# A change to a kernel

A Trainium2 kernel in raw Bass for eight cores. Each change is traced through the code before it is run; then its result is given, and at the end why.

## The inputs

From the reference program:

~~~python
D_MODEL = 2048
BATCH = 1
SEQ = 512
DEPTH = 1
CHUNK = 64
QBLK = 128
N_MIXERS = 3
EPS = 1e-6
MLA_HEADS = 16
MLA_Q_LORA = 512
MLA_KV_LORA = 512
MLA_NOPE = 128
MLA_ROPE = 64
MLA_V = 128
ROPE_THETA = 10000.0
CONV_WIDTH = 3
SSM_D_INNER = 2 * D_MODEL
SSM_HEAD_DIM = 64
SSM_HEADS = SSM_D_INNER // SSM_HEAD_DIM
SSM_GROUPS = 8
SSM_STATE = 128
SSM_CONV = 4
SSM_CONV_DIM = SSM_D_INNER + 2 * SSM_GROUPS * SSM_STATE
SSM_IN_DIM = 2 * SSM_D_INNER + 2 * SSM_GROUPS * SSM_STATE + SSM_HEADS
MLP_HIDDEN = 4 * D_MODEL
N_MLA_LAYERS = len(range(0, DEPTH, N_MIXERS))
N_CONV_LAYERS = len(range(1, DEPTH, N_MIXERS))
N_SSM_LAYERS = len(range(2, DEPTH, N_MIXERS))
kernel_name = "hybrid_mla_shortconv_ssd_trunk"
~~~

The reference program's inputs, by name, type and shape, before any split over the cores:

~~~text
x: float32 [1, 512, 2048]
c: float32 [1, 2048]
positions: int32 [1, 512]
ada_w: float32 [1, 2, 2048, 6144]
ada_b: float32 [1, 2, 6144]
norm_pre: float32 [1, 2, 2048]
norm_post: float32 [1, 2, 2048]
mla_w_down: float32 [1, 2048, 1088]
mla_q_norm: float32 [1, 512]
mla_w_uq: float32 [1, 512, 3072]
mla_kv_norm: float32 [1, 512]
mla_w_ukv: float32 [1, 512, 4096]
mla_w_o: float32 [1, 2048, 2048]
conv_w_in: float32 [0, 2048, 6144]
conv_w: float32 [0, 3, 2048]
conv_w_out: float32 [0, 2048, 2048]
ssm_w_in: float32 [0, 2048, 10304]
ssm_conv_w: float32 [0, 4, 6144]
ssm_conv_b: float32 [0, 6144]
ssm_dt_bias: float32 [0, 64]
ssm_a_log: float32 [0, 64]
ssm_d: float32 [0, 64]
ssm_norm: float32 [0, 4096]
ssm_w_out: float32 [0, 4096, 2048]
mlp_up: float32 [1, 2048, 8192]
mlp_down: float32 [1, 8192, 2048]
~~~

## The kernel

This version passes the check below. Parts that the changes do not touch are left out, as marked.

~~~python
from contextlib import ExitStack
import numpy as np
import concourse.bass as bass
from concourse import mybir
F32 = mybir.dt.float32
F32R = mybir.dt.float32r
I32 = mybir.dt.int32
ALU = mybir.AluOpType
ACT = mybir.ActivationFunctionType
AX_X = mybir.AxisListType.X
P = 128
CORES = 8
D = 2048
KT = D // P
TOK = 512
OWN = TOK // CORES
TT = TOK // P
LORA = 512
LT = LORA // P
HEADS = 16
PAIRS = HEADS // 2
NOPE, ROPE, VDIM = 128, 64, 128
HIDDEN = 4 * D
CH = 512
CHUNKS = HIDDEN // CH
SCALE = float(NOPE + ROPE) ** -0.5
EPS = 1e-6
MASKED = -1.0e30
UNIT = 2048
ACCS = 12
ACC_UNITS = 8
ADA_UNITS = ACCS * ACC_UNITS
GATE1, SHIFT2, SCALE2, GATE2 = (32, 48, 64, 80)
C_BIAS = 0
C_C = C_BIAS + 8 * ACCS
C_PRE = C_C + KT
C_POST = C_PRE + 2 * KT
C_QN = C_POST + 2 * KT
C_FREQ = C_QN + LT
N_PC = C_FREQ + 1
RAW = 14
SPLIT = 3
def mlp_steps():
    steps = [("up", 0)]
    for c in range(1, CHUNKS - 1):
        steps += [("up", c)] + [("dn", c - 1)] * (c < CHUNKS - 2)
    return steps + [("up", CHUNKS - 1)] + [("dn", c) for c in range(CHUNKS - 3, CHUNKS)]
STEPS = mlp_steps()
TURN_IN = {STEPS[s + 1]: c for s, (kind, c) in enumerate(STEPS) if kind == "up" and c}
PARTS_IN = {STEPS[s + 2 if c else 1]: c for s, (kind, c) in enumerate(STEPS) if kind == "up"}
def ada_after(kind, c):
    return 2 if (kind, c) == STEPS[0] or kind == "dn" and c < 7 else 0
def stream_order():
    order, ada = [], iter(range(ADA_UNITS))
    def fill(n):
        order.extend(("ada", next(ada)) for _ in range(n))
    def weights(kind, a, b, every=0):
        for n, i in enumerate(range(a, b)):
            order.append((kind, i))
            if every and n % every == every - 1:
                fill(1)
    for j in range(4):
        fill(7 if j == 3 else 8)
        if j == 0:
            order.append(("rope", 0))
# ... lines 66 to 86 left out
def is_split(x):
    kind, i = x
    return kind == "up" and i % 4 != 2 or kind == "dn" and i != 4 * CHUNKS - 5
ORDER = stream_order()
AT = {x: n for n, x in enumerate(ORDER)}
NUMBER = {x: n for n, x in enumerate(x for x in ORDER if x[0] not in ("ada", "rope"))}
SPLITS = [x for x in ORDER if is_split(x)]
PART = {x: n for n, x in enumerate(SPLITS)}
QUARTERED = SPLITS[-4:]
def trunk(nc, xt, x_own, pos, mask, params, kv_gain, units, out):
    ctx = ExitStack()
    def sb(name, shape, dt=F32):
        return ctx.enter_context(nc.sbuf_tensor(name, shape, dt))
    def sem(name):
        return ctx.enter_context(nc.semaphore(name))
    raw = sb("raw", [P, RAW, UNIT])
    feat = sb("feat", [P, KT, TOK])
    with ExitStack() as attention:
        def early_sb(name, shape):
            return attention.enter_context(nc.sbuf_tensor(name, shape, F32))
        latent = early_sb("latent", [P, 2 * UNIT])
        work_q = early_sb("work_q", [P, 2 * UNIT])
        work_p = early_sb("work_p", [P, 2 * UNIT])
        heads = early_sb("heads", [P, UNIT])
    split = sb("split", [P, SPLIT, 2, UNIT], F32R)
    h2_parts = sb("h2_parts", [P, UNIT], F32R)
    small = sb("small", [P, 1024], F32R)
    cq_t = sb("cq_t", [P, LT, 2, OWN])
    kr = sb("kr", [P, TOK])
    acc = sb("acc", [P, 2, 1024])
    wide = sb("wide", [P, 512])
    mask_u = sb("mask_u", [P, P], F32R)
    ident = sb("ident", [P, P])
    ones = sb("ones", [P, P])
    two_eye = sb("two_eye", [P, OWN])
    pcol = sb("pcol", [P, N_PC])
    vec = sb("vec", [P, 8 * ACCS])
    gain = sb("gain", [P, 2, KT])
    gcol = sb("gcol", [P, KT])
    csil = sb("csil", [P, 2, KT])
    stat = sb("stat", [P, 64])
    ps = ctx.enter_context(nc.psum_tensor("ps", [P, 8, 512], F32))
    ckv, ckv_t = (latent[:, i * UNIT:(i + 1) * UNIT].rearrange("p (k n) -> p k n", k=4) for i in (0, 1))
    w_rope = work_p[:, 0:UNIT].rearrange("p (k m) -> p k m", k=KT)
    p_t = work_p[:].rearrange("p (k m) -> p k m", k=TT)
    qp = work_q[:].rearrange("p (k m) -> p k m", k=LT)
    early = work_q[:]
    trig = early[:, 0:1024].rearrange("p (i t) -> p i t", i=2)
    kv_row = early[:, 1024:1536]
    ang, turns, part = (early[:, 2048 + 512 * i:2560 + 512 * i] for i in range(3))
    pos_row, pos_f = early[0:1, 1536:2048], early[0:1, 3072:3584]
    mask_row = early[0:1, 3584:4096]
    qn = heads[:, 0:1024].rearrange("p (h q) -> p h q", h=HEADS)
    q_rows = heads[:, 0:1024]
    qr = heads[:, 1024:2048].rearrange("p (a m) -> p a m", a=PAIRS)
    h2 = h2_parts[:].rearrange("p (k i q) -> p k i q", k=KT, i=2)
    h2_st = h2_parts[:].rearrange("p (k m) -> p k m", k=KT)
    mask_v = small[:, 0:512]
    cq_mv = cq_t[:].rearrange("p k i q -> p k (i q)")
    hid = small[:].rearrange("p (b k i q) -> p b k i q", b=2, k=4, i=2)
    hid_st = small[:].rearrange("p (b k m) -> p b k m", b=2, k=4)
    area = [feat[:, 4 * i:4 * i + 4, :].rearrange("p k t -> p (k t)") for i in range(4)]
    res, gate = (area[i][0:OWN, :] for i in (1, 3))
    y, lower = area[0][0:OWN, :], area[2][0:OWN, :]
    cq_rows, cq_scrap = area[2][0:OWN, 0:512], area[2][0:OWN, 512:1024]
    q_cos, q_sin = area[2][:, 1024:1536], area[2][:, 1536:2048]
    key_cos, key_sin = area[3][:, 0:512], area[3][:, 512:1024]
    prob = area[2][:, 0:1024].rearrange("p (b n) -> p b n", b=2)
    x2n = area[2][0:OWN, :]
    h2_f = area[0][:, 0:1024].rearrange("p (k q) -> p k q", k=KT)
    up_rows = area[2][:, 0:1024].rearrange("p (b n) -> p b n", b=2)
    relu = area[2][:, 1024:1536].rearrange("p (b n) -> p b n", b=2)
    square = area[2][:, 1536:2048].rearrange("p (b k q) -> p b k q", b=2, k=4)
    sq_ring = acc[:, 1, :].rearrange("p (b t) -> p b t", b=2)
    blocks = [slice(n * 512, (n + 1) * 512) for n in range(4)]
    def parts_of(x):
        slot = PART[x] % SPLIT
        return split[:, slot, 0, :], split[:, slot, 1, :]
    def tiled(v, n):
        return v.rearrange("p (k n) -> p k n", k=n)
    par_full, kv_full, pos_full, mask_full, own_full = (sem(n) for n in ("par_full", "kv_full", "pos_full", "mask_full", "own_full"))
    x_full = [sem(f"x_full{i}") for i in range(4)]
    raw_full = [sem(f"raw_full{s}") for s in range(RAW)]
    piece_full = {(x, n): sem(f"piece_full{x[1]}_{n}") for x in QUARTERED for n in range(4)}
    piece_hi, piece_lo = sem("piece_hi"), sem("piece_lo")
    hi_done, lo_done, unit_used, rope_out = sem("hi_done"), sem("lo_done"), sem("unit_used"), sem("rope_out")
    consts, ones_done, dve_own = sem("consts"), sem("ones_done"), sem("dve_own")
    c_exp, ada_step, col_ps, col_done = sem("c_exp"), sem("ada_step"), sem("col_ps"), sem("col_done")
    sq_done, sq_ps, rms_sd, rms_inv, xn_done = (sem(n) for n in ("sq_done", "sq_ps", "rms_sd", "rms_inv", "xn_done"))
    h_mod, h_used, ang_done, trig_done, mask_done = (sem(n) for n in ("h_mod", "h_used", "ang_done", "trig_done", "mask_done"))
    cq_sq, cq_sd, cq_inv, cq_out, cqt_ps, cq_done = (sem(n) for n in ("cq_sq", "cq_sd", "cq_inv", "cq_out", "cqt_ps", "cq_done"))
    kv_sq, kv_sd, kv_mul, kvt_ps, kvt_out = (sem(n) for n in ("kv_sq", "kv_sd", "kv_mul", "kvt_ps", "kvt_out"))
    pos_cast, row_ps, pos_used, kv_out = sem("pos_cast"), sem("row_ps"), sem("pos_used"), sem("kv_out")
    kr_done, heads_out, rot_read, qr_done = sem("kr_done"), sem("heads_out"), sem("rot_read"), sem("qr_done")
    qp_ps, qp_out = sem("qp_ps"), sem("qp_out")
    s_ps, nbias, s_exp, p_norm, pt_ps, pt_out = (sem(n) for n in ("s_ps", "nbias", "s_exp", "p_norm", "pt_ps", "pt_out"))
    o_ps, o_out, ao_out = sem("o_ps"), sem("o_out"), sem("ao_out")
    diag_done, gate_ps, gate_out = sem("diag_done"), sem("gate_ps"), sem("gate_out")
    mix_ps, dn_ps, low_out, y_add = sem("mix_ps"), sem("dn_ps"), sem("low_out"), sem("y_add")
    y_sq, y_sum, y_sd, y_gate, y_gate_pool, res_done = (sem(n) for n in ("y_sq", "y_sum", "y_sd", "y_gate", "y_gate_pool", "res_done"))
    r_sq, r_sum, r_sd, xn2_done, h2_ps, h2_mod, h2_hi, h2_lo = (sem(n) for n in (
        "r_sq", "r_sum", "r_sd", "xn2_done", "h2_ps", "h2_mod", "h2_hi", "h2_lo"))
    up_out, ut_ps, relu_done, sqr_done, hid_hi, hid_lo = (sem(n) for n in (
        "up_out", "ut_ps", "relu_done", "sqr_done", "hid_hi", "hid_lo"))
    out_done, out_put = sem("out_done"), sem("out_put")
    def filled(eng, x):
        u = AT[x]
        eng.wait_ge(raw_full[u % RAW], 16 * (u // RAW + 1))
        return raw[:, u % RAW, :]
    def used(eng, x):
        eng.wait_ge(unit_used, NUMBER[x] + 1)
    def read(eng, x):
        if x[0] == "ada":
            eng.wait_ge(ada_step, 2 * x[1] + 2)
        elif x[0] == "rope":
            eng.wait_ge(rope_out, 2)
        elif is_split(x):
            eng.wait_ge(lo_done, PART[x] + 1)
        else:
            used(eng, x)
    eps_col = stat[:, 63:64]
    def free_bank(c):
        return 2 + (c - 1) % 2
    def sum_bank(a):
        return 6 if a < 10 else free_bank(GATE2_SUMS + a - 10)
    def gate_bank(n, q):
        return free_bank(GATE2_ROWS + q) if n else 4
    block = ctx.enter_context(nc.Block())
    @block.sync
    def _(sp):
        sp.dma_start(pcol[:], params).then_inc(par_full, 16)
        for u, x in enumerate(ORDER):
            if u >= RAW:
                read(sp, ORDER[u - RAW])
            src = units[x[0]][x[1]]
            if x not in QUARTERED:
                sp.dma_start(raw[:, u % RAW, 0:src.shape[1]], src).then_inc(raw_full[u % RAW], 16)
            else:
                for n in range(4):
                    sp.dma_start(raw[:, u % RAW, blocks[n]], src[:, blocks[n]]).then_inc(piece_full[x, n], 16)
            if u < 4:
                sp.dma_start(feat[:, 4 * u:4 * u + 4, :], xt[:, 4 * u:4 * u + 4, :]).then_inc(x_full[u], 16)
        for n in range(4):
            sp.wait_ge(out_done, n + 1)
            sp.dma_start(out[:, blocks[n]], y[:, blocks[n]]).then_inc(out_put, 16)
        sp.wait_ge(out_put, 16 * 4)
    @block.gpsimd
    def _(pool):
        G = nc.gpsimd
        G.memset(ident[:], 0.0).then_inc(consts, 1)
        G.memset(two_eye[:], 0.0).then_inc(consts, 1)
        G.memset(mask_u[:].bitcast(F32), 0.0).then_inc(consts, 1)
        G.memset(qr, 0.0).then_inc(consts, 1)
        G.memset(mask_v.bitcast(F32), 0.0).then_inc(consts, 1)
        pool.wait_ge(consts, 5)
        G.affine_select(out=ident[:], in_=ident[:], compare_op=ALU.not_equal, fill=1.0, base=0,
                        pattern=[[-1, P]], channel_multiplier=1).then_inc(consts, 1)
        G.affine_select(out=two_eye[:], in_=two_eye[:], compare_op=ALU.not_equal, fill=1.0, base=0,
                        pattern=[[-1, OWN]], channel_multiplier=1).then_inc(consts, 1)
        pool.wait_ge(consts, 7)
        G.affine_select(out=two_eye[:], in_=two_eye[:], compare_op=ALU.not_equal, fill=1.0, base=-OWN,
                        pattern=[[-1, OWN]], channel_multiplier=1).then_inc(consts, 1)
        G.memset(mask_u[0:1, :].bitcast(F32), 1.0).then_inc(consts, 1)
        pool.wait_ge(rms_inv, 1)
        for k in range(KT):
            G.tensor_tensor(feat[:, k, :], feat[:, k, :], wide[:], ALU.mult).then_inc(xn_done, 1)
        for n in (0, 1):
            pool.wait_ge(gate_out, 8)
            pool.wait_ge(y_add, n + 1)
            G.tensor_tensor(lower[:, blocks[n]], y[:, blocks[n]], gate[:, blocks[n]], ALU.mult).then_inc(y_gate_pool, 1)
    @block.scalar
    def _(act):
        A = nc.scalar.activation
        act.dma_start(pos_row.bitcast(I32), pos).then_inc(pos_full, 16)
        act.dma_start(kv_row[0:1, :], kv_gain).then_inc(kv_full, 16)
        act.dma_start(mask_row, mask).then_inc(mask_full, 16)
        act.wait_ge(par_full, 16)
        A(csil[:, 1, :], pcol[:, C_C:C_C + KT], ACT.Exp, scale=-1.0).then_inc(c_exp, 1)
        act.wait_ge(row_ps, 2)
        A(kv_row, ps[:, 1, :], ACT.Copy).then_inc(kv_out, 1)
        for k in range(KT):
            if k % 4 == 0:
                act.wait_ge(x_full[k // 4], 16)
            if k >= 2:
                act.wait_ge(sq_ps, k - 1)
            A(sq_ring[:, k % 2, :], feat[:, k, :], ACT.Square).then_inc(sq_done, 1)
        act.wait_ge(sq_ps, KT)
        A(wide[:], ps[:, 7, :], ACT.Sqrt, bias=eps_col, scale=1.0 / D).then_inc(rms_sd, 1)
        src = filled(act, ("rope", 0))[:, 0:1024].rearrange("p (k a e) -> p k a e", k=KT, a=2)
        for d in (0, 1):
            A(w_rope.rearrange("p k (a d e) -> p k a d e", a=2, d=2)[:, :, :, d, :], src, ACT.Copy).then_inc(rope_out, 1)
        act.wait_ge(mask_full, 16)
        act.wait_ge(consts, 9)
        A(mask_v[0:1, :], mask_row, ACT.Copy).then_inc(mask_done, 1)
        for j in range(4):
            for k in range(4 * j, 4 * j + 4):
                act.wait_ge(xn_done, k + 1)
                act.wait_ge(col_done, j + 1)
                A(feat[:, k, :], feat[:, k, :], ACT.Identity, scale=gain[:, 0, k:k + 1],
                  bias=vec[:, 8 * j + k % 4:8 * j + k % 4 + 1]).then_inc(h_mod, 1)
            if j == 2:
                act.wait_ge(ang_done, 1)
                for i in (0, 1):
                    A(trig[:, i, :], trig[:, i, :], ACT.Sin).then_inc(trig_done, 1)
        used(act, ("cq", 3))
        A(cq_scrap, ps[0:OWN, 5, :], ACT.Square, accum_out=stat[0:OWN, 40:41]).then_inc(cq_sq, 1)
        act.wait_ge(cq_sq, 1)
        A(stat[0:OWN, 41:42], stat[0:OWN, 40:41], ACT.Sqrt, bias=eps_col[0:OWN], scale=1.0 / LORA).then_inc(cq_sd, 1)
        act.wait_ge(cq_inv, 1)
        A(cq_rows, ps[0:OWN, 5, :], ACT.Copy, scale=stat[0:OWN, 42:43]).then_inc(cq_out, 1)
        used(act, ("ckv", 3))
        for t in range(TT):
            A(ckv_t[:, t, :], ps[:, t, :], ACT.Square, accum_out=stat[:, t:t + 1]).then_inc(kv_sq, 1)
        act.wait_ge(kv_sq, TT)
        A(stat[:, 4:8], stat[:, 0:4], ACT.Sqrt, bias=eps_col, scale=1.0 / LORA).then_inc(kv_sd, 1)
        act.wait_ge(h_used, KT)
        act.dma_start(res, x_own).then_inc(own_full, 16)
        def four_heads(bank):
            return ps[:, bank, :].rearrange("p (h i q) -> p h i q", h=4, i=2)
        for i in range(4):
            used(act, ("uq", i))
            A(qn[:, 4 * i:4 * i + 4, :], four_heads((5, 7)[i % 2])[:, :, 0, :], ACT.Copy).then_inc(heads_out, 1)
        for rc in range(LT):
            act.wait_ge(kvt_ps, rc + 1)
            A(ckv_t[:, rc, :], ps[:, rc, :], ACT.Copy).then_inc(kvt_out, 1)
        for h in range(HEADS):
            if h % 4 == 3:
                used(act, ("uk", h // 4))
            else:
                act.wait_ge(qp_ps, h - h // 4 + 1)
            A(qp[:, :, h * OWN:(h + 1) * OWN], four_heads((5, 7)[h % 2])[:, :, h % 2, :], ACT.Copy).then_inc(qp_out, 1)
        def exps(p):
            act.wait_ge(nbias, p + 1)
            if p >= 2:
                act.wait_ge(pt_ps, p - 1)
            b = p % 2
            A(prob[:, b, :], ps[:, b, :], ACT.Exp, bias=stat[:, 12 + b:13 + b], scale=SCALE,
              accum_out=stat[:, 14 + b:15 + b]).then_inc(s_exp, 1)
        def turned(p):
            act.wait_ge(pt_ps, p + 1)
            A(p_t[:, :, p * P:(p + 1) * P], ps[:, 2 + p % 2, :].rearrange("p (k m) -> p k m", k=TT), ACT.Copy).then_inc(pt_out, 1)
        def weighted(g):
            for b in (0, 1):
                act.wait_ge(o_ps, 2 * g + b + 1)
                A(qp[:, 2 * b:2 * b + 2, 256 * g:256 * g + 256], ps[:, 4 + b, :].rearrange("p (k m) -> p k m", k=2),
                  ACT.Copy).then_inc(o_out, 1)
        def values(g):
            used(act, ("uv", g))
            v = four_heads(7)
            to = qn[:, 4 * g:4 * g + 4, :].rearrange("p (a b) q -> p a b q", b=2)
            for b in (0, 1):
                op_ = A(to[:, :, b, :], v.rearrange("p (a b) i q -> p a b i q", b=2)[:, :, b, b, :], ACT.Copy)
                op_.then_inc(ao_out, 1)
        def gate_rows(n, q):
            act.wait_ge(gate_ps, 4 * n + q + 1)
            A(gate[:, blocks[q]], ps[0:OWN, gate_bank(n, q), :], ACT.Copy).then_inc(gate_out, 1)
# ... lines 343 to 368 left out
        def hi(x):
            n = PART[x]
            src = filled(act, x)
            used(act, SPLITS[n - SPLIT] if n >= SPLIT else ("uv", 3))
            A(parts_of(x)[0], src, ACT.Copy).then_inc(hi_done, 1)
        def mean_square(stage):
            c = 24 + 8 * stage
            for n in range(4):
                if stage:
                    act.wait_ge(y_add, n + 1)
                elif n < 3:
                    act.wait_ge(mix_ps, n + 1)
                else:
                    used(act, ("wo", HEADS - 1))
                if n:
                    act.wait_ge(y_sq, 4 * stage + n)
                src = y[:, blocks[n]] if stage else ps[0:OWN, n, :]
                A(wide[0:OWN, :], src, ACT.Square, accum_out=stat[0:OWN, c + n:c + n + 1]).then_inc(y_sq, 1)
            act.wait_ge(y_sum, stage + 1)
            A(stat[0:OWN, c + 5:c + 6], stat[0:OWN, c + 4:c + 5], ACT.Sqrt, bias=eps_col[0:OWN], scale=1.0 / D).then_inc(y_sd, 1)
        mean_square(0)
        hi(("up", 0))
# ... lines 391 to 393 left out
        act.wait_ge(r_sum, 1)
        A(stat[0:OWN, 49:50], stat[0:OWN, 48:49], ACT.Sqrt, bias=eps_col[0:OWN], scale=1.0 / D).then_inc(r_sd, 1)
        hi(("up", 1))
        for g in (0, 1):
# ... lines 398 to 400 left out
        def hidden_out(c):
            b = c % 2
            used(act, ("up", 4 * c + 3))
            if c >= 2:
                act.wait_ge(ut_ps, c - 1)
            A(up_rows[:, b, :], ps[:, 2 + b, :], ACT.Copy).then_inc(up_out, 1)
        def hidden_hi(c):
            b = c % 2
            act.wait_ge(ut_ps, c + 1)
            if c >= 2:
                act.wait_ge(sqr_done, c - 1)
            A(relu[:, b, :], ps[:, b, 0:256], ACT.Relu).then_inc(relu_done, 1)
            act.wait_ge(relu_done, c + 1)
            if c >= 2:
                used(act, ("dn", 4 * (c - 2) + 3))
            A(hid[:, b, :, 0, :], relu[:, b, :].rearrange("p (k q) -> p k q", k=4), ACT.Square).then_inc(hid_hi, 1)
        def piece_hi_of(x, n):
            act.wait_ge(piece_full[x, n], 16)
            used(act, SPLITS[PART[x] - SPLIT])
            A(parts_of(x)[0][:, blocks[n]], raw[:, AT[x] % RAW, blocks[n]], ACT.Copy).then_inc(piece_hi, 1)
        hidden_out(0)
        for step in STEPS[1:]:
            kind, c = step
            for i in range(4):
                x = (kind, 4 * c + i)
                if x in QUARTERED:
                    for n in range(4):
                        piece_hi_of(x, n)
                elif is_split(x):
                    hi(x)
                if i == 1 and step in PARTS_IN:
                    hidden_hi(PARTS_IN[step])
                if i == 1 and step in TURN_IN:
                    hidden_out(TURN_IN[step])
            if kind == "dn" and 0 <= c + 1 - GATE2_ROWS < 4:
                gate_rows(1, c + 1 - GATE2_ROWS)
        for n in range(4):
            act.wait_ge(dn_ps, n + 1)
            A(lower[:, blocks[n]], ps[OWN:P, 4 + n, :], ACT.Copy).then_inc(low_out, 1)
        mean_square(1)
    @block.vector
    def _(dve):
        own = [0]
        V = nc.vector
        def link(op_):
            own[0] += 1
            op_.then_inc(dve_own, 1)
            dve.wait_ge(dve_own, own[0])
        V.memset(eps_col, EPS)
        V.memset(ones[:], 1.0).then_inc(ones_done, 1)
        dve.wait_ge(pos_full, 16)
        V.tensor_copy(pos_f, pos_row.bitcast(I32)).then_inc(pos_cast, 1)
        dve.wait_ge(c_exp, 1)
        link(V.tensor_scalar(csil[:, 1, :], csil[:, 1, :], 1.0, None, ALU.add))
        link(V.reciprocal(csil[:, 0, :], csil[:, 1, :]))
        link(V.tensor_tensor(csil[:, 0, :], pcol[:, C_C:C_C + KT], csil[:, 0, :], ALU.mult))
        done = [0]
        def ada(n):
            for u in range(done[0], done[0] + n):
                a, i = divmod(u, ACC_UNITS)
                src = filled(dve, ("ada", u)).rearrange("p (k n) -> p k n", k=2)
                for k in (0, 1):
                    row, to = 2 * i + k, acc[:, a % 2, :]
                    if row == 0:
                        if a == 1:
                            dve.wait_ge(sq_ps, KT)
                        if a >= 2:
                            dve.wait_ge(col_ps, a - 1)
                        op_ = V.tensor_scalar(to, src[:, k], csil[:, 0, 0:1], None, ALU.mult)
                    else:
                        dve.wait_ge(ada_step, 2 * u + k)
                        op_ = V.scalar_tensor_tensor(out=to, in0=src[:, k], scalar=csil[:, 0, row:row + 1], in1=to,
                                                     op0=ALU.mult, op1=ALU.add)
                    op_.then_inc(ada_step, 1)
            done[0] += n
        def columns(a):
            dve.wait_ge(col_ps, a + 1)
            cols = slice(8 * a, 8 * a + 8)
            link(V.tensor_tensor(vec[:, cols], ps[:, sum_bank(a), 0:8], pcol[:, cols], ALU.add))
            if a < 4:
                k = slice(4 * a, 4 * a + 4)
                op_ = V.scalar_tensor_tensor(out=gain[:, 0, k], in0=vec[:, 8 * a + 4:8 * a + 8], scalar=1.0,
                                             in1=pcol[:, C_PRE + 4 * a:C_PRE + 4 * a + 4], op0=ALU.add, op1=ALU.mult)
            else:
                op_ = V.tensor_copy(stat[:, 52:53], vec[:, 8 * a:8 * a + 1])
            op_.then_inc(col_done, 1)
        turn, magic, edge = 6.283185307179586, 12582912.0, 3.1415925
        c1, c2 = 6.28125, 0.0019350051879882812
        def angles():
            dve.wait_ge(row_ps, 1)
            V.tensor_scalar(ang, ps[:, 0, :], pcol[:, C_FREQ:C_FREQ + 1], None, ALU.mult).then_inc(pos_used, 1)
            dve.wait_ge(pos_used, 1)
        def reduced(i, shift):
            to = trig[:, i, :]
            link(V.tensor_scalar(turns, ang, 1.0 / turn, shift, ALU.mult, ALU.add))
            link(V.tensor_scalar(turns, turns, magic, None, ALU.add))
            link(V.tensor_scalar(turns, turns, -magic, None, ALU.add))
            for n, c in enumerate((c1, c2, turn - c1 - c2)):
                link(V.tensor_scalar(part, turns, -c, None, ALU.mult))
                link(V.tensor_tensor(to, to if n else ang, part, ALU.add))
            link(V.tensor_scalar(to, to, shift * turn, None, ALU.add))
            link(V.tensor_scalar(to, to, edge, -edge, ALU.min, ALU.max))
        ada(1)
        angles()
        ada(1)
        reduced(0, 0.25)
        ada(4)
        dve.wait_ge(rms_sd, 1)
        V.reciprocal(wide[:], wide[:]).then_inc(rms_inv, 1)
        ada(2)
        columns(0)
        reduced(1, 0.0)
        V.tensor_scalar(trig[0:64, 1, :], trig[0:64, 1, :], -1.0, None, ALU.mult).then_inc(ang_done, 1)
        ada(8)
        columns(1)
        ada(8)
        columns(2)
        ada(8)
        columns(3)
        ada(6)
        dve.wait_ge(cq_sd, 1)
        V.reciprocal(stat[0:OWN, 42:43], stat[0:OWN, 41:42]).then_inc(cq_inv, 1)
        dve.wait_ge(cqt_ps, 1)
        V.tensor_tensor(cq_t[:], ps[:, 7, 0:256].rearrange("p (k q) -> p k q", k=LT).unsqueeze(2).broadcast_to([P, LT, 2, OWN]),
                        pcol[:, C_QN:C_QN + LT].unsqueeze(2).unsqueeze(3).broadcast_to([P, LT, 2, OWN]), ALU.mult).then_inc(cq_done, 1)
        dve.wait_ge(kv_sd, 1)
        link(V.reciprocal(stat[:, 8:12], stat[:, 4:8]))
        dve.wait_ge(kv_out, 1)
        for t in range(TT):
            V.scalar_tensor_tensor(out=ckv[:, t, :], in0=ps[:, t, :], scalar=stat[:, 8 + t:9 + t], in1=kv_row,
                                   op0=ALU.mult, op1=ALU.mult).then_inc(kv_mul, 1)
        dve.wait_ge(h_used, KT)
        dve.wait_ge(trig_done, 2)
        V.tensor_tensor(key_cos, ps[:, 4, :], trig[:, 0, :], ALU.mult)
        V.tensor_tensor(key_sin[0:64], ps[64:128, 4, :], trig[0:64, 1, :], ALU.mult)
        link(V.tensor_tensor(key_sin[64:128], ps[0:64, 4, :], trig[64:128, 1, :], ALU.mult))
        V.tensor_tensor(kr[:], key_cos, key_sin, ALU.add).then_inc(kr_done, 1)
        ada(44 - done[0])
        pair_cos, pair_sin = (t.rearrange("p (a q) -> p a q", a=PAIRS) for t in (q_cos, q_sin))
        for i in (4, 5):
            used(dve, ("uq", i))
            v = ps[:, (5, 7)[i % 2], :].rearrange("p (a i q) -> p a i q", a=4, i=2)[:, :, 0, :]
            a = slice(4 * (i - 4), 4 * (i - 3))
            cos, sin = (trig[:, n, 0:OWN].unsqueeze(1).broadcast_to([P, 4, OWN]) for n in (0, 1))
            V.tensor_tensor(pair_cos[:, a], v, cos, ALU.mult)
            V.tensor_tensor(pair_sin[0:64, a], v[64:128], sin[0:64], ALU.mult)
            op_ = V.tensor_tensor(pair_sin[64:128, a], v[0:64], sin[64:128], ALU.mult)
            op_.then_inc(rot_read, 1)
        dve.wait_ge(rot_read, 2)
        dve.wait_ge(consts, 9)
        for r in range(4):
            rows, cols = slice(32 * r, 32 * r + 32), slice(OWN * (r % 2), OWN * (r % 2) + OWN)
            V.tensor_tensor(qr[rows, :, cols], pair_cos[rows], pair_sin[rows], ALU.add).then_inc(qr_done, 1)
        columns(4)
        ada(48 - done[0])
        def soft(p):
            b = p % 2
            dve.wait_ge(s_ps, p + 1)
            link(V.reduce_max(stat[:, 16 + b:17 + b], ps[:, b, :], AX_X))
            V.tensor_scalar(stat[:, 12 + b:13 + b], stat[:, 16 + b:17 + b], -SCALE, None, ALU.mult).then_inc(nbias, 1)
            dve.wait_ge(s_exp, p + 1)
            link(V.reciprocal(stat[:, 18 + b:19 + b], stat[:, 14 + b:15 + b]))
            V.tensor_scalar(prob[:, b, :], prob[:, b, :], stat[:, 18 + b:19 + b], None, ALU.mult).then_inc(p_norm, 1)
        def diagonals(n, q):
            if 4 * n + q:
                dve.wait_ge(gate_ps, 4 * n + q)
            V.tensor_tensor(wide[:].rearrange("p (k m) -> p k m", k=4), ident[:].unsqueeze(1).broadcast_to([P, 4, P]),
                            gcol[:, 4 * q:4 * q + 4].unsqueeze(2).broadcast_to([P, 4, P]), ALU.mult).then_inc(diag_done, 1)
        def gate_columns(n, vector):
            link(V.tensor_tensor(gcol[:], vec[:, vector:vector + KT], pcol[:, C_POST + n * KT:C_POST + (n + 1) * KT], ALU.mult))
        soft(0)
        ada(1)
        soft(1)
        ada(2)
        columns(5)
        soft(2)
        ada(2)
        soft(3)
        ada(3)
        soft(4)
        ada(2)
        columns(6)
        soft(5)
        ada(3)
        soft(6)
        ada(2)
        soft(7)
        gate_columns(0, GATE1)
        diagonals(0, 0)
        ada(70 - done[0])
        columns(7)
        ada(3)
        for q in range(1, 4):
            diagonals(0, q)
            ada(1)
        columns(8)
        V.scalar_tensor_tensor(out=gain[:, 1, 0:8], in0=vec[:, SCALE2:SCALE2 + 8], scalar=1.0,
                               in1=pcol[:, C_PRE + KT:C_PRE + KT + 8], op0=ALU.add, op1=ALU.mult)
        ada(80 - done[0])
        def row_scale(stage):
            c = 24 + 8 * stage
            dve.wait_ge(y_sq, 4 * stage + 4)
            V.reduce_sum(stat[0:OWN, c + 4:c + 5], stat[0:OWN, c:c + 4], AX_X).then_inc(y_sum, 1)
            dve.wait_ge(y_sd, stage + 1)
            link(V.reciprocal(stat[0:OWN, c + 6:c + 7], stat[0:OWN, c + 5:c + 6]))
            return stat[0:OWN, c + 6:c + 7]
        for n in range(4):
# ... lines 608 to 613 left out
        for n in range(4):
            V.scalar_tensor_tensor(out=res[:, blocks[n]], in0=y[:, blocks[n]], scalar=y_inv, in1=res[:, blocks[n]],
                                   op0=ALU.mult, op1=ALU.add).then_inc(res_done, 1)
        columns(9)
        V.scalar_tensor_tensor(out=gain[:, 1, 8:16], in0=vec[:, SCALE2 + 8:SCALE2 + 16], scalar=1.0,
                               in1=pcol[:, C_PRE + KT + 8:C_PRE + 2 * KT], op0=ALU.add, op1=ALU.mult)
        dve.wait_ge(r_sq, 4)
        V.reduce_sum(stat[0:OWN, 48:49], stat[0:OWN, 44:48], AX_X).then_inc(r_sum, 1)
        dve.wait_ge(r_sd, 1)
        link(V.reciprocal(stat[0:OWN, 50:51], stat[0:OWN, 49:50]))
        for n in range(4):
            V.tensor_scalar(x2n[:, blocks[n]], res[:, blocks[n]], stat[0:OWN, 50:51], None, ALU.mult).then_inc(xn2_done, 1)
        def lo(x):
            src = filled(dve, x)
            dve.wait_ge(hi_done, PART[x] + 1)
            high, low = parts_of(x)
            V.tensor_tensor(low, src, high.bitcast(F32), ALU.subtract).then_inc(lo_done, 1)
        lo(("up", 0))
        dve.wait_ge(res_done, 4)
        for g in (0, 1):
            dve.wait_ge(h2_ps, g + 1)
            v = h2_f[:, 8 * g:8 * g + 8, :]
            link(V.tensor_tensor(v, ps[:, g, :].rearrange("p (k q) -> p k q", k=8),
                                 gain[:, 1, 8 * g:8 * g + 8].unsqueeze(2).broadcast_to([P, 8, OWN]), ALU.mult))
            V.tensor_tensor(v, v, vec[:, SHIFT2 + 8 * g:SHIFT2 + 8 * g + 8].unsqueeze(2).broadcast_to([P, 8, OWN]),
                            ALU.add).then_inc(h2_mod, 1)
            dve.wait_ge(h2_hi, g + 1)
            V.tensor_tensor(h2[:, 8 * g:8 * g + 8, 1, :], v, h2[:, 8 * g:8 * g + 8, 0, :].bitcast(F32),
                            ALU.subtract).then_inc(h2_lo, 1)
        lo(("up", 1))
        lo(("up", 3))
        ada(ada_after(*STEPS[0]))
        def hidden_lo(c):
            b = c % 2
            dve.wait_ge(relu_done, c + 1)
            if c >= 2:
                used(dve, ("dn", 4 * (c - 2) + 3))
            v = relu[:, b, :].rearrange("p (k q) -> p k q", k=4)
            V.tensor_tensor(square[:, b], v, v, ALU.mult).then_inc(sqr_done, 1)
            dve.wait_ge(sqr_done, c + 1)
            dve.wait_ge(hid_hi, c + 1)
            V.tensor_tensor(hid[:, b, :, 1, :], square[:, b], hid[:, b, :, 0, :].bitcast(F32), ALU.subtract).then_inc(hid_lo, 1)
        def piece_lo_of(x, n):
            dve.wait_ge(piece_hi, 4 * QUARTERED.index(x) + n + 1)
            high, low = (v[:, blocks[n]] for v in parts_of(x))
            V.tensor_tensor(low, raw[:, AT[x] % RAW, blocks[n]], high.bitcast(F32), ALU.subtract).then_inc(piece_lo, 1)
        for step in STEPS[1:]:
# ... lines 661 to 674 left out
            if kind == "dn" and 0 <= c + 1 - GATE2_SUMS < 2:
                columns(11 + c - GATE2_SUMS)
            ada(ada_after(*step))
        for n in range(4):
            dve.wait_ge(low_out, n + 1)
            V.tensor_tensor(y[:, blocks[n]], ps[0:OWN, 4 + n, :], lower[:, blocks[n]], ALU.add).then_inc(y_add, 1)
        for n in (2, 3):
            dve.wait_ge(y_add, n + 1)
# ... lines 683 to 686 left out
        for n in range(4):
            V.scalar_tensor_tensor(out=y[:, blocks[n]], in0=lower[:, blocks[n]], scalar=y_inv, in1=res[:, blocks[n]],
                                   op0=ALU.mult, op1=ALU.add).then_inc(out_done, 1)
    @block.tensor
    def _(pe):
        M = nc.tensor.matmul
        def col_sum(a):
            pe.wait_ge(ada_step, 2 * ACC_UNITS * (a + 1))
            if a:
                pe.wait_ge(col_done, a)
            for i in range(8):
                op_ = M(ps[:, sum_bank(a), i:i + 1], acc[:, a % 2, i * P:(i + 1) * P], ones[:, 0:1],
                        start=True, stop=True)
            op_.then_inc(col_ps, 1)
# ... lines 701 to 704 left out
        M(ps[:, 1, :], ones[0:1, :], kv_row[0:1, :], start=True, stop=True).then_inc(row_ps, 1)
        for k in range(KT):
            pe.wait_ge(sq_done, k + 1)
            M(ps[:, 7, :], ones[:], sq_ring[:, k % 2, :], start=k == 0, stop=k == KT - 1).then_inc(sq_ps, 1)
        pe.wait_ge(pos_used, 1)
        pe.wait_ge(kv_out, 1)
        for j in range(4):
# ... lines 712 to 714 left out
            for i in range(4):
                k = 4 * j + i
                first, last = k == 0, k == KT - 1
                pe.wait_ge(h_mod, k + 1)
                op_ = M(ps[0:OWN, 5, :], feat[:, k, 0:OWN], w_q[:, i, :], start=first, stop=last)
                if i == 3:
                    op_.then_inc(unit_used, 1)
                for t in range(TT):
                    op_ = M(ps[:, t, :], feat[:, k, t * P:(t + 1) * P], w_kv[:, i, :], start=first, stop=last)
                if i == 3:
                    op_.then_inc(unit_used, 1)
                if k == 0:
                    pe.wait_ge(rope_out, 2)
                M(ps[:, 4, :], w_rope[:, k, :], feat[:, k, :], start=first, stop=last).then_inc(h_used, 1)
        pe.wait_ge(cq_out, 1)
        pe.wait_ge(consts, 9)
# ... lines 731 to 750 left out
        for h in range(HEADS):
# ... lines 752 to 754 left out
            if h < 2:
                pe.wait_ge(rot_read, 2)
            else:
                pe.wait_ge(qp_out, h - 1)
            c = (h - h % 2) * OWN
            for rc in range(LT):
                op_ = M(ps[:, (5, 7)[h % 2], rc * P:(rc + 1) * P], w[:, n, rc * P:(rc + 1) * P], q_rows[:, c:c + P],
                        start=True, stop=True)
            op_.then_inc(unit_used if n == 3 else qp_ps, 1)
        def scores(p):
            pe.wait_ge(qp_out, 2 * p + 2)
# ... lines 766 to 776 left out
            M(o, mask_u[:], mask_v, start=False, stop=True).then_inc(s_ps, 1)
        def turn(p):
            pe.wait_ge(p_norm, p + 1)
            if p >= 2:
                pe.wait_ge(pt_out, p - 1)
            for k in range(TT):
                op_ = nc.tensor.transpose(ps[:, 2 + p % 2, k * P:(k + 1) * P], prob[:, p % 2, k * P:(k + 1) * P], ident[:])
            op_.then_inc(pt_ps, 1)
        def weigh(g):
            pe.wait_ge(pt_out, 2 * g + 2)
            if g == 0:
                pe.wait_ge(qp_out, HEADS)
            else:
                pe.wait_ge(o_out, 2 * g)
            for rc in range(LT):
                o = ps[:, 4 + rc // 2, (rc % 2) * 256:(rc % 2) * 256 + 256]
                for k in range(TT):
                    op_ = M(o, ckv[:, k, rc * P:(rc + 1) * P], p_t[:, k, 256 * g:256 * g + 256], start=k == 0, stop=k == TT - 1)
                if rc % 2:
                    op_.then_inc(o_ps, 1)
        def values(g):
            w = tiled(filled(pe, ("uv", g)), LT)
            pe.wait_ge(o_out, 2 * g + 2)
            if g:
                pe.wait_ge(ao_out, 2 * g)
            for n in range(4):
                c = (4 * g + n - n % 2) * OWN
                for rc in range(LT):
                    op_ = M(ps[:, 7, n * P:(n + 1) * P], w[:, rc, n * P:(n + 1) * P], qp[:, rc, c:c + P],
                            start=rc == 0, stop=rc == LT - 1)
            op_.then_inc(unit_used, 1)
        def gate_spread(n, q):
            pe.wait_ge(diag_done, 4 * n + q + 1)
            if 4 * n + q:
                pe.wait_ge(gate_out, 4 * n + q)
            M(ps[0:OWN, gate_bank(n, q), :], ones[:, 0:OWN], wide[:], start=True, stop=True).then_inc(gate_ps, 1)
        def mix(h):
            w = filled(pe, ("wo", h))
            if h % 4 == 0:
                pe.wait_ge(ao_out, 2 * (h // 4) + 2)
            if h == 0:
                pe.wait_ge(s_exp, PAIRS)
                pe.wait_ge(pt_out, PAIRS)
            for n in range(4):
                op_ = M(ps[0:OWN, n, :], qn[:, h, :], w[:, blocks[n]], start=h == 0, stop=h == HEADS - 1)
                if h == HEADS - 1 and n < 3:
                    op_.then_inc(mix_ps, 1)
            op_.then_inc(unit_used, 1)
        scores(0)
        scores(1)
        col_sum(5)
        turn(0)
        scores(2)
        turn(1)
        scores(3)
        weigh(0)
        turn(2)
        scores(4)
        col_sum(6)
        values(0)
        turn(3)
        scores(5)
        weigh(1)
        turn(4)
        scores(6)
        values(1)
        turn(5)
        scores(7)
        weigh(2)
        turn(6)
        turn(7)
        values(2)
        weigh(3)
# ... lines 850 to 866 left out
        def split_product(o, st, x, cols, first, last):
            high, low = parts_of(x)
            M(o, st, low[:, cols], start=first, stop=False)
            return M(o, st, high[:, cols], start=False, stop=last)
        def up(c, i):
# ... lines 872 to 876 left out
            if is_split(x):
                pe.wait_ge(lo_done, PART[x] + 1)
            else:
                w = filled(pe, x)
            for k in range(4):
                if is_split(x):
                    op_ = split_product(ps[:, 2 + c % 2, :], h2_st[:, 4 * i + k, :], x, blocks[k],
                                        i == 0 and k == 0, i == 3 and k == 3)
                else:
                    op_ = M(ps[0:OWN, 2 + c % 2, :], h2_f[:, 4 * i + k, :], w[:, blocks[k]], start=False, stop=False)
            op_.then_inc(unit_used, 1)
        def hidden(c):
            pe.wait_ge(up_out, c + 1)
            if c == 0:
                pe.wait_ge(h2_lo, 2)
            if c >= 2:
                pe.wait_ge(relu_done, c - 1)
            for k in range(4):
                op_ = M(ps[:, c % 2, k * OWN:(k + 1) * OWN], up_rows[:, c % 2, k * P:(k + 1) * P], two_eye[:], start=True, stop=True)
            op_.then_inc(ut_ps, 1)
        def down(c, i):
# ... lines 898 to 904 left out
            for n in range(4):
                if is_split(x):
# ... lines 907 to 909 left out
                    if last:
                        op_.then_inc(dn_ps, 1)
                else:
                    op_ = M(ps[0:OWN, 4 + n, :], square[:, c % 2, i, :], w[:, blocks[n]], start=False, stop=False)
            if not last:
# ... lines 915 to 918 left out
        for step in STEPS[1:]:
# ... lines 920 to 925 left out
            for i in range(4):
                if i == 3 and step in TURN_IN:
                    hidden(TURN_IN[step])
                if kind == "up":
                    up(c, i)
                else:
                    down(c, i)
            if kind == "up":
# ... lines 934 to 940 left out
KINDS = {"ada": ADA_UNITS, "rope": 1, "ckv": 4, "cq": 4, "uq": 6, "uk": 4, "uv": 4, "wo": 16, "up": 4 * CHUNKS, "dn": 4 * CHUNKS}
def build_program(bacc):
    nc = bacc.Bacc("TRN2", target_bir_lowering=False, num_devices=CORES, dynamic_dma_scratch_size=1024)
    def inp(name, shape, dt=F32):
        return nc.dram_tensor(name, shape, dt, kind="ExternalInput").ap()
    xt, x_own = inp("xt", (P, KT, TOK)), inp("x_own", (OWN, D))
    pos, mask = inp("pos", (1, TOK), I32), inp("mask", (1, TOK))
    params, kv_gain = inp("params", (P, N_PC)), inp("kv_gain", (1, LORA))
    units = {kind: inp(f"w_{kind}", (n, P, 1024 if kind == "rope" else UNIT)) for kind, n in KINDS.items()}
    out = nc.dram_tensor("out", (OWN, D), F32, kind="ExternalOutput").ap()
    trunk(nc, xt, x_own, pos, mask, params, kv_gain, units, out)
    return nc
def tiles(w, n):
    rows, cols = w.shape
    return np.ascontiguousarray(w.reshape(rows // (n * P), n, P, cols).transpose(0, 2, 1, 3).reshape(-1, P, n * cols))
def as_columns(v):
    return v.reshape(-1, P).T
def kernel(x, c, positions, ada_w, ada_b, norm_pre, norm_post, mla_w_down, mla_q_norm, mla_w_uq, mla_kv_norm,
# ... lines 959 to 965 left out
    def ada_cols(w):
        first, second = w[0], w[1]
        sets = [np.concatenate([first[..., 512 * j:512 * j + 512], first[..., D + 512 * j:D + 512 * j + 512]], -1) for j in range(4)]
        for v in (first[..., 2 * D:], second[..., 0:D], second[..., D:2 * D], second[..., 2 * D:]):
            sets += [v[..., 0:1024], v[..., 1024:2048]]
        return sets
# ... lines 972 to 978 left out
    def by_columns(w, n, cols):
        return np.concatenate([tiles(w[:, i:i + cols], n) for i in range(0, w.shape[1], cols)])
    shared = {
        "w_ada": np.concatenate([tiles(w, 2) for w in ada_cols(ada_w[0])]),
        "w_rope": tiles(w_down[:, 2 * LORA:], KT),
        "w_ckv": tiles(w_down[:, LORA:2 * LORA], 4),
        "w_cq": tiles(w_down[:, :LORA], 4),
# ... lines 986 to 994 left out
    shared["params"] = np.ascontiguousarray(np.concatenate(
        [as_columns(v) for v in ada_cols(ada_b[0])]
        + [as_columns(v) for v in (c[0], norm_pre[0], norm_post[0], mla_q_norm[0])]
        + [np.tile(freq, 4).reshape(P, 1)], 1))
    in_maps = []
    for core in range(CORES):
# ... lines 1001 to 1003 left out
        in_maps.append(dict(
            shared,
            xt=np.ascontiguousarray(rows[chunks].reshape(TOK, KT, P).transpose(2, 1, 0)),
            x_own=np.ascontiguousarray(rows[core]),
            pos=np.ascontiguousarray(positions.reshape(CORES, OWN)[chunks].reshape(1, TOK)),
# ... lines 1009 to 1012 left out
~~~

## The check

Each version is built for the chip and then run in the instruction-level simulator with its race detector on. The run must end, and the outputs must be finite and agree with the reference within bounds. A version can fail by a data race, a semaphore race, a deadlock, NaN or inf, wrong values, a read of memory that it has not written, or a refusal by the build. The simulator fills memory that was never written with NaN and refuses most reads of bytes that still belong to an earlier tile.

## Change 1, to the kernel above

~~~diff
--- before.py
+++ after.py
@@ -133,7 +133,7 @@
     early = work_q[:]
     trig = early[:, 0:1024].rearrange("p (i t) -> p i t", i=2)
     kv_row = early[:, 1024:1536]
-    ang, turns, part = (early[:, 2048 + 512 * i:2560 + 512 * i] for i in range(3))
+    ang, turns, angle = (early[:, 2048 + 512 * i:2560 + 512 * i] for i in range(3))
     pos_row, pos_f = early[0:1, 1536:2048], early[0:1, 3072:3584]
     mask_row = early[0:1, 3584:4096]
     qn = heads[:, 0:1024].rearrange("p (h q) -> p h q", h=HEADS)
@@ -214,7 +214,10 @@
     block = ctx.enter_context(nc.Block())
     @block.sync
     def _(sp):
-        sp.dma_start(pcol[:], params).then_inc(par_full, 16)
+        for i in range(4):
+            sp.dma_start(feat[:, 4 * i:4 * i + 4, :], xt[:, 4 * i:4 * i + 4, :]).then_inc(x_full[i], 16)
+            if i == 0:
+                sp.dma_start(pcol[:], params).then_inc(par_full, 16)
         for u, x in enumerate(ORDER):
             if u >= RAW:
                 read(sp, ORDER[u - RAW])
@@ -224,8 +227,6 @@
             else:
                 for n in range(4):
                     sp.dma_start(raw[:, u % RAW, blocks[n]], src[:, blocks[n]]).then_inc(piece_full[x, n], 16)
-            if u < 4:
-                sp.dma_start(feat[:, 4 * u:4 * u + 4, :], xt[:, 4 * u:4 * u + 4, :]).then_inc(x_full[u], 16)
         for n in range(4):
             sp.wait_ge(out_done, n + 1)
             sp.dma_start(out[:, blocks[n]], y[:, blocks[n]]).then_inc(out_put, 16)
@@ -284,10 +285,11 @@
                 act.wait_ge(col_done, j + 1)
                 A(feat[:, k, :], feat[:, k, :], ACT.Identity, scale=gain[:, 0, k:k + 1],
                   bias=vec[:, 8 * j + k % 4:8 * j + k % 4 + 1]).then_inc(h_mod, 1)
-            if j == 2:
+            if j == 0:
                 act.wait_ge(ang_done, 1)
-                for i in (0, 1):
-                    A(trig[:, i, :], trig[:, i, :], ACT.Sin).then_inc(trig_done, 1)
+                for r in (slice(0, 64), slice(64, 128)):
+                    A(trig[r, 0, :], angle[0:64], ACT.Sin).then_inc(trig_done, 1)
+                    A(trig[r, 1, :], angle[64:128], ACT.Sin, scale=-1.0 if r.start == 0 else 1.0).then_inc(trig_done, 1)
         used(act, ("cq", 3))
         A(cq_scrap, ps[0:OWN, 5, :], ACT.Square, accum_out=stat[0:OWN, 40:41]).then_inc(cq_sq, 1)
         act.wait_ge(cq_sq, 1)
@@ -450,10 +452,11 @@
         V.memset(ones[:], 1.0).then_inc(ones_done, 1)
         dve.wait_ge(pos_full, 16)
         V.tensor_copy(pos_f, pos_row.bitcast(I32)).then_inc(pos_cast, 1)
-        dve.wait_ge(c_exp, 1)
-        link(V.tensor_scalar(csil[:, 1, :], csil[:, 1, :], 1.0, None, ALU.add))
-        link(V.reciprocal(csil[:, 0, :], csil[:, 1, :]))
-        link(V.tensor_tensor(csil[:, 0, :], pcol[:, C_C:C_C + KT], csil[:, 0, :], ALU.mult))
+        def silu():
+            dve.wait_ge(c_exp, 1)
+            link(V.tensor_scalar(csil[:, 1, :], csil[:, 1, :], 1.0, None, ALU.add))
+            link(V.reciprocal(csil[:, 0, :], csil[:, 1, :]))
+            link(V.tensor_tensor(csil[:, 0, :], pcol[:, C_C:C_C + KT], csil[:, 0, :], ALU.mult))
         done = [0]
         def ada(n):
             for u in range(done[0], done[0] + n):
@@ -490,27 +493,25 @@
             dve.wait_ge(row_ps, 1)
             V.tensor_scalar(ang, ps[:, 0, :], pcol[:, C_FREQ:C_FREQ + 1], None, ALU.mult).then_inc(pos_used, 1)
             dve.wait_ge(pos_used, 1)
-        def reduced(i, shift):
-            to = trig[:, i, :]
-            link(V.tensor_scalar(turns, ang, 1.0 / turn, shift, ALU.mult, ALU.add))
+        def reduced():
+            cos, sin = slice(0, 64), slice(64, 128)
+            V.tensor_scalar(turns[sin], ang[sin], 1.0 / turn, None, ALU.mult)
+            link(V.tensor_scalar(turns[cos], ang[cos], 1.0 / turn, 0.25, ALU.mult, ALU.add))
             link(V.tensor_scalar(turns, turns, magic, None, ALU.add))
             link(V.tensor_scalar(turns, turns, -magic, None, ALU.add))
             for n, c in enumerate((c1, c2, turn - c1 - c2)):
-                link(V.tensor_scalar(part, turns, -c, None, ALU.mult))
-                link(V.tensor_tensor(to, to if n else ang, part, ALU.add))
-            link(V.tensor_scalar(to, to, shift * turn, None, ALU.add))
-            link(V.tensor_scalar(to, to, edge, -edge, ALU.min, ALU.max))
+                link(V.scalar_tensor_tensor(out=angle, in0=turns, scalar=-c, in1=angle if n else ang,
+                                            op0=ALU.mult, op1=ALU.add))
+            link(V.tensor_scalar(angle[cos], angle[cos], 0.25 * turn, None, ALU.add))
+            V.tensor_scalar(angle, angle, edge, -edge, ALU.min, ALU.max).then_inc(ang_done, 1)
+        angles()
+        reduced()
+        silu()
         ada(1)
-        angles()
-        ada(1)
-        reduced(0, 0.25)
-        ada(4)
         dve.wait_ge(rms_sd, 1)
         V.reciprocal(wide[:], wide[:]).then_inc(rms_inv, 1)
-        ada(2)
+        ada(7)
         columns(0)
-        reduced(1, 0.0)
-        V.tensor_scalar(trig[0:64, 1, :], trig[0:64, 1, :], -1.0, None, ALU.mult).then_inc(ang_done, 1)
         ada(8)
         columns(1)
         ada(8)
@@ -530,7 +531,7 @@
             V.scalar_tensor_tensor(out=ckv[:, t, :], in0=ps[:, t, :], scalar=stat[:, 8 + t:9 + t], in1=kv_row,
                                    op0=ALU.mult, op1=ALU.mult).then_inc(kv_mul, 1)
         dve.wait_ge(h_used, KT)
-        dve.wait_ge(trig_done, 2)
+        dve.wait_ge(trig_done, 4)
         V.tensor_tensor(key_cos, ps[:, 4, :], trig[:, 0, :], ALU.mult)
         V.tensor_tensor(key_sin[0:64], ps[64:128, 4, :], trig[0:64, 1, :], ALU.mult)
         link(V.tensor_tensor(key_sin[64:128], ps[0:64, 4, :], trig[64:128, 1, :], ALU.mult))
~~~

### Trace

1. The diff, hunk by hunk.
 - Views of `work_q`: `part` becomes `angle`, with the same columns 3072:3584.
 - Sync queue: the four `feat` loads move ahead of the unit stream, and `pcol` moves behind the first of them. Semaphores `x_full[0..3]`, `par_full`.
 - The old `if u < 4` `feat` loads are removed.
 - Scalar: the Sin pass moves from j == 2 to j == 0 and becomes four half-partition activations from `angle` into `trig`. `trig_done` goes from 2 increments to 4.
 - Vector: the c_exp wait and three csil operations are wrapped in `silu()`.
 - Vector: `reduced` is rewritten over `turns` and `angle`. `angles(); reduced(); silu(); ada(1)` is the new order, then the reciprocal of `wide`, `ada(7)`, `columns(0)`. The second `reduced` and the `trig[0:64, 1]` negation are removed.
 - Vector: the wait before `key_cos` becomes `trig_done` 4.

2. View `angle`. It shares columns 3072:3584 with `pos_f = early[0:1, 3072:3584]`, row 0. Could `angle` overwrite `pos_f` while the tensor engine still reads it? The first write to `angle` follows `dve.wait_ge(row_ps, 1)` in `angles()`. The increments of `row_ps` are two: one printed, for `kv_row` into bank 1, and an earlier one in left-out lines 701 to 704, which must fill bank 0, because `angles()` reads `ps[:, 0, :]` after count 1. The old `part` was written at the same columns behind the same wait, which is still in place. `mask_row` starts at 3584 and does not touch 3072:3584. Closed.

3. Sync queue. `x_full[i]` still gets one increment of 16 per quarter, and the scalar engine waits `x_full[k // 4]` at 16 for k = 0, 4, 8, 12. Nothing writes `feat` before that. The unit loop still counts `raw_full[u % RAW]` alone. The value of `par_full` is still 16, now from the second DMA on the queue, issued behind a 128 x 4 x 512 x 4 byte load, which is 1 MiB. The Trainium skill's DMA page says that DMAs are not ordered by their queue and that the completion semaphore is the ordering available. So for every reader of `pcol` a path of waits from `par_full` is looked for. The one printed wait is on the scalar engine: `act.wait_ge(par_full, 16)`, followed by the Exp which increments `c_exp`. The readers on the vector engine are taken in step 6.

4. Scalar Sin. For r = 0:64, `trig[0:64, 0]` takes sin of `angle[0:64]` and `trig[0:64, 1]` takes sin of minus `angle[64:128]`. For r = 64:128 the same sources go to the upper rows with scale 1.0. Is this the old content? The frequencies are `np.tile(freq, 4).reshape(P, 1)`, so partition p and p + 64 hold the same frequency. `angle[0:64]` carries the quarter turn and gives the cosine; the sine half is negated in rows 0:64 as the removed operation did. The clamp to ±3.1415925 is symmetric, so scale -1.0 stays in range. Input and output of different start partitions, 0 and 64, have a printed counterpart on this engine: `A(lower[:, blocks[n]], ps[OWN:P, 4 + n, :], ACT.Copy)`.
 Four increments reach `trig_done` 4, and the vector wait asks for 4, so `key_cos` reads a full `trig`. `ang_done` is incremented once, by the clamp, and the clamp comes before all of `silu` and `ada`, so the j == 0 wait cannot block on `columns(0)`. Closed.

5. `reduced`. `turns[sin]` is written without a semaphore and `turns[cos]` through `link`. Is the first half landed when the add of `magic` reads all of `turns`? The wait on `dve_own` follows the second instruction, and the Trainium skill says that the VectorE queue is strict FIFO and that a semaphore or one intervening Vector operation removes the stale read. Here there are both. Each of the three `scalar_tensor_tensor` operations computes turns * (-c) + previous, with `ang` on n = 0 and `angle` on n = 1, 2, and each is linked. The quarter turn is added to partitions 0:64 and linked before the clamp reads them. Values match the former two-step form. All SBUF input pairs start at partition 0. Closed.

6. Order of `angles()` and `silu()`. The operation in `angles()` is `V.tensor_scalar(ang, ps[:, 0, :], pcol[:, C_FREQ:C_FREQ + 1], None, ALU.mult)`. C_FREQ is column 180 of the 181 columns that the `params` DMA writes. Which wait orders this read behind that DMA?
 Before the change the vector stream ran `dve.wait_ge(c_exp, 1)` ahead of everything that reads `pcol`, and `c_exp` is reached only after `par_full` 16. Now that wait is inside `silu()`, called after `angles()` and `reduced()`.
 What the vector engine has waited for at the new read: `pos_full` 16 and `row_ps` 1. `pos_full` is from `act.dma_start(pos_row...)`, a different transfer on a different queue. The scalar engine issues that DMA before `par_full` is waited for, so `pos_full` carries nothing of it.
 `row_ps` 1 comes from the tensor engine. The matmul needs `pos_f`, hence `pos_cast`, which the vector engine increments after `pos_full`, and `ones`, hence `ones_done`. Its line and waits are in the left-out 701 to 704; none of the data it needs depends on `pcol`. All tensor-engine operands seen for this stage are `ones`, `pos_f`, `kv_row`. The printed `row_ps` increment, the second, concerns `kv_row`.
 So no printed line links `par_full` to the read of `pcol[:, 180]`. The DMA write and this vector read are unordered.

7. Likely timing of that pair. `pcol` is now queued behind 1 MiB, which the skill's DMA table measures at 6.15 µs in its own setting, while the position row is 2 KiB on the scalar queue. The read may therefore come before the write, and then column 180 is still NaN fill. The missing order is the same fault whichever way the timing falls.

8. Remaining places. `silu()` runs before `ada(1)`, which reads `csil[:, 0]`; `c_exp` is waited for there. `ada(1)` plus `ada(7)` is eight units, the `ACC_UNITS` of accumulator 0, so `ada_step` is 16 and the column sum for a = 0 can go. The wait for `rms_sd` needs the sixteen Squares and `sq_ps` 16, none of which needs more than `ada(1)`; `pos_used` is incremented in `angles()` beforehand. Later `ada(8)` calls keep the totals 16, 24, 32. The `ada` units' slots in the ring of 14 raw slots are freed by `ada_step` as before. No cycle appears.

9. Weighing. The geometry, the sine signs, the `trig_done` count and the slot reuse all close. The `pcol` read in `angles()` has lost the `c_exp` wait that stood for `par_full`, and the load of `pcol` was pushed later at the same time. The missing order is present on every schedule. A NaN fill read is the other face of it, dependent on timing. The forecast is that the race detector reports the DMA write of `pcol` against the vector read; the reservation is the four left-out tensor lines.

Verdict before the run: it fails with a data race (chance of passing: 5 in 100).

### Result

The version failed with a data race.

~~~text
RaceCondition: Single-core race (core 0)
READ(pcol) without proper synchronization with prior op WRITE(pcol) that updates par_full to 16, but this READ only waited on par_full >= 0. The prior op is SDMA packets on HWDGE queue of SP (qSPDynamicHW) engines 0,1,2,3,4,5,6,7,8,9,10,11,12,13,14,15 (#1 on engine 0).
Prior Instruction I-53 :  SP DMACopy out=[dt.float32@pcol_set:[[181, 128], [1, 181]]] in=[dt.float32@params_set:[[181, 128], [1, 181]]] queue=qSPDynamicHW mode=Copy oob_is_err=True cce_op=AluOpType.bypass single_packet=False ant_dge_precooked=True  update:S[par_full]+=16
Current Instruction I-1443 : DVE TensorScalarPtr wait:S[row_ps]>=1 out=[dt.float32@work_q_set+2048:[[4096, 128], [1, 512]]] in=[dt.float32@ps_set:[[4096, 128], [1, 512]], dt.float32@pcol_set+180:[[181, 128], [1, 1]]] op0=AluOpType.mult reverse0=False op1=AluOpType.bypass reverse1=False apply_transpose=False is_tensor_scalar_addr=False is_scalar_tensor_tensor=False is_tensor_tensor_scan=False negate_second_output=False  update:S[pos_used]++1
~~~

## Trying a fix

Step 6 found it: DVE reads `pcol` column 180 behind `row_ps` 1, without `par_full` 16, since `silu()` took the `c_exp` wait past `angles()`. A repair needs that order before the read. A direct `par_full` wait in `angles()` keeps the new sequence; later readers inherit it.

~~~diff
--- before.py
+++ after.py
@@ -491,4 +491,5 @@
         c1, c2 = 6.28125, 0.0019350051879882812
         def angles():
+            dve.wait_ge(par_full, 16)
             dve.wait_ge(row_ps, 1)
             V.tensor_scalar(ang, ps[:, 0, :], pcol[:, C_FREQ:C_FREQ + 1], None, ALU.mult).then_inc(pos_used, 1)
~~~

`par_full` has one increment, 16, from the `pcol` DMA, which waits for nothing on the Vector engine, so the wait cannot close a cycle. It orders the read of column 180 and every later Vector read of `pcol`. No count or space changes. What remains is a second fault that the early stop hid, in the half-partition Sin pass or the reuse of `work_q`; the printed waits cover both, so a pass is likely. Chance of passing: 90 in 100.

The patched version passed the check.

The pass bears out the cause; a chip was not tried. The wait cures the fault and adds no more order than the read needs. The change keeps its load order and its late `silu()`; only a start of `ang` before `pcol` lands is given up. Waiting on `c_exp` there would add the Exp too. The forecast says "the printed waits cover both", but the `pos_f` read before `angle` reuses its columns is in left-out lines 701 to 704.

## Why change 1 failed

The rule comes from the Trainium skill's DMA page: a DMA's data is known to have landed only at its full completion count, and a reader has to be ordered behind that count by waits. Before the change, one wait at the head of the vector stream, reached through the scalar engine's Exp, protected all its reads of `pcol`. A chip could be harmed: the read could take stale frequencies (not run).

The trace in hindsight. The forecast before the run was right, and step 6 decided it. Step 3's "alone" is wrong in passing: the unit loop also counts `piece_full` for the quartered units, which changes nothing here. Step 6 lists `pos_f` among the operands seen, though the matmul that would read it is in the left-out lines. Step 2, and step 6 for the tensor-engine waits, rested on left-out lines; the reported `par_full` count of 0 settles for step 6 that those lines carried no such order, and says nothing of step 2. Step 7's remark on timing and NaN is a guess. No second fault showed; the Sin, `angle` and `ada` regrouping that steps 4, 5 and 8 closed stand in the patched version, which passed.

To carry over. When work is moved ahead of a wait on the same engine, list every read or write in that work that leaned on the wait for any buffer, here `pcol` through `c_exp`, and find each a remaining path of waits or explicit drains to the access it must follow, here for the `pcol` DMA to its full count.
